# A change to a kernel

A Trainium2 kernel in Tile. Each change is traced through the code before it is run; then its result is given, and at the end why.

## The inputs

From the reference program:

~~~python
D_MODEL = 1024
BATCH = 1
SEQ = 256
DEPTH = 1
D_RNN = 1024
RNN_BLOCKS = 16
RNN_BW = D_RNN // RNN_BLOCKS
CONV_W = 4
LRU_C = 8.0
N_HEADS = 16
N_KV = 4
HEAD_DIM = 64
GROUP = N_HEADS // N_KV
WINDOW = 128
BLOCK_Q = 128
Q_DIM = N_HEADS * HEAD_DIM
KV_DIM = N_KV * HEAD_DIM
N_EXPERTS = 32
TOP_K = 4
D_FF = 1024
SWIGLU_LIMIT = 7.0
SWIGLU_ALPHA = 1.702
MOE_BLOCK = 128
EPS = 1e-6
SPLITS = (D_RNN, D_RNN, Q_DIM, KV_DIM, KV_DIM, D_MODEL, D_MODEL)
D_IN = sum(SPLITS)
kernel_name = "hybrid_rglru_swa_sink_moe_block"
_drawn_inputs = setup_inputs
def setup_inputs(seed: int = 0) -> dict:
    key = jax.random.key(seed)
    ks = jax.random.split(key, 24)
    f32 = jnp.float32
    L = DEPTH
    def nrm(k, shape, scale):
        return jax.random.normal(k, shape, f32) * scale
    def gain(k, shape):
        return 1.0 + 0.05 * jax.random.normal(k, shape, f32)
    u = jax.random.uniform(ks[12], (L, D_RNN), f32, 0.9, 0.999)
    sig = u ** (1.0 / LRU_C)
    rg_lambda = jnp.log(sig) - jnp.log1p(-sig)
    return {
        "x": nrm(ks[0], (BATCH, SEQ, D_MODEL), 1.0),
        "c": nrm(ks[1], (BATCH, D_MODEL), 1.0),
        "w_ada": nrm(ks[2], (L, D_MODEL, 6 * D_MODEL), 0.5 * D_MODEL ** -0.5),
        "b_ada": nrm(ks[3], (L, 6 * D_MODEL), 0.02),
        "norm_pre_mix": gain(ks[4], (L, D_MODEL)),
        "norm_post_mix": gain(ks[5], (L, D_MODEL)),
        "norm_pre_ffn": gain(ks[6], (L, D_MODEL)),
        "norm_post_ffn": gain(ks[7], (L, D_MODEL)),
        "w_in": nrm(ks[8], (L, D_MODEL, D_IN), D_MODEL ** -0.5),
        "b_in": nrm(ks[9], (L, D_IN), 0.02),
        "conv_w": nrm(ks[10], (L, CONV_W, D_RNN), CONV_W ** -0.5),
        "conv_b": nrm(ks[11], (L, D_RNN), 0.02),
        "rg_w_a": nrm(ks[13], (L, RNN_BLOCKS, RNN_BW, RNN_BW), RNN_BW ** -0.5),
        "rg_b_a": nrm(ks[14], (L, D_RNN), 0.02),
        "rg_w_x": nrm(ks[15], (L, RNN_BLOCKS, RNN_BW, RNN_BW), RNN_BW ** -0.5),
        "rg_b_x": nrm(ks[16], (L, D_RNN), 0.02),
        "rg_lambda": rg_lambda,
        "attn_sinks": nrm(ks[17], (L, N_HEADS), 0.5),
        "w_o_rnn": nrm(ks[18], (L, D_RNN, D_MODEL), D_RNN ** -0.5),
        "w_o_attn": nrm(ks[19], (L, Q_DIM, D_MODEL), Q_DIM ** -0.5),
        "w_out": nrm(ks[20], (L, D_MODEL, D_MODEL), D_MODEL ** -0.5),
        "router_w": nrm(ks[21], (L, D_MODEL, N_EXPERTS), D_MODEL ** -0.5),
        "router_b": nrm(ks[22], (L, N_EXPERTS), 0.01),
        "moe_w1": nrm(jax.random.fold_in(ks[23], 0), (L, N_EXPERTS, D_MODEL, 2 * D_FF), D_MODEL ** -0.5),
        "moe_b1": nrm(jax.random.fold_in(ks[23], 1), (L, N_EXPERTS, 2 * D_FF), 0.02),
        "moe_w2": nrm(jax.random.fold_in(ks[23], 2), (L, N_EXPERTS, D_FF, D_MODEL), D_FF ** -0.5),
        "moe_b2": nrm(jax.random.fold_in(ks[23], 3), (L, N_EXPERTS, D_MODEL), 0.02),
    }
def setup_inputs(seed=0):
    import zlib
    import numpy as np
    out = dict(_drawn_inputs(seed))
    spreads = {}
    factors = {'norm_post_ffn': 4.123,
     'rg_b_a': 8.0,
     'rg_b_x': 8.0,
     'attn_sinks': 4.331,
     'router_b': 3.359,
     'moe_b1': 8.0,
     'moe_b2': 8.0}
    for name, (base, spread) in spreads.items():
        noise = np.random.default_rng([zlib.crc32(name.encode()), seed]).standard_normal(out[name].shape)
        drawn = base * np.exp(spread * noise) if base else spread * noise
        out[name] = __import__('jax').numpy.asarray(drawn.astype(out[name].dtype))
    for name, factor in factors.items():
        out[name] = (out[name] * factor).astype(out[name].dtype)
    return out
~~~

## The kernel

This version passes the check below. Parts that the changes do not touch are left out, as marked.

~~~python
import math
from contextlib import ExitStack
import concourse.bass as bass
import concourse.tile as tile
from concourse import mybir
from concourse._compat import with_exitstack
F32 = mybir.dt.float32
F32R = mybir.dt.float32r
I32 = mybir.dt.int32
AF = mybir.ActivationFunctionType
OP = mybir.AluOpType
AX = mybir.AxisListType
ENG = mybir.EngineType
P = 128
D = 1024
S = 256
KC = D // P
NH = 16
# ... lines 19 to 24 stand in the diff
RING = 18
WARM = 5
KW = (2, 2, 1)
NEG = -1.0e30
PLAN = {0: ('', 'g0 s1'), 1: ('', 'h0 c1 s0 c0'), 2: ('A', 'g1 m1 A'), 3: ('R1 A M00 m0', 'h1 A R0 X00'), 4: ('d1 M01', 's3 X01'), 5: ('d0 M02', 'X02 E00 D0 A M10 A'), 6: ('', 'M11 N00 X10 M12'), 7: ('E01 s2 X11 N01', 'X12 T000 A'), 8: ('P00 T010', 'E10 c2 A T011'), 9: ('P01 m2', 'N10 c3 E11'), 10: ('', 'N11 D1 g3 q0 q1 S0 T100'), 11: ('P10 A T110', 'R2 T111 g2 m3'), 12: ('R3 P11', 'h2 A'), 13: ('S1', 'h3 d2 D2 d3 D3 A'), 14: ('', 'q2 S2 q3 y0 S3'), 15: ('A y2', ''), 16: ('y1', 'A'), 17: ('', 'A y3'), 19: ('', 'A A')}
ISSUE = {-1: 'wwaww', 0: 'aw', 2: 'w', 5: 'a', 8: 'aw', 11: 'w', 14: 'aa', 19: 'aw', 21: 'w', 22: 'aw', 28: 'w', 29: 'w', 31: 'w', 33: 'a', 36: 'aa', 37: 'aw', 42: 'w', 43: 'wawwa', 49: 'w', 50: 'w', 52: 'awa', 54: 'w', 60: 'w', 64: 'e', 69: 'ww', 71: 'e', 72: 'e', 74: 'e', 76: 'eee'}
BIG = 3.0e38
VEC = {}
_o = 0
for _n, _w in (("b_ada", 48), ("n_pre_mix", 8), ("n_post_mix", 8), ("n_pre_ffn", 8), ("n_post_ffn", 8),
               ("b_xr", 8), ("b_gr", 8), ("b_q", 8), ("b_k", 2), ("b_ga_r", 8), ("b_ga_a", 8),
# ... lines 36 to 42 left out
def tile_hybrid_block(ctx: ExitStack, tc: tile.TileContext, x_in, c, vecs, rows, w_ada, w_g1, w_qk, w_v, w_gate,
                      w_bd, w_or, w_oa, w_o, w_router, w1, b1, w2, b2, out):
    nc = tc.nc
    consts = ctx.enter_context(tc.tile_pool(name="consts", bufs=1))
    big = ctx.enter_context(tc.tile_pool(name="big", bufs=1))
    ring = ctx.enter_context(tc.tile_pool(name="ring", bufs=RING))
    sm = ctx.enter_context(tc.tile_pool(name="sm", bufs=2))
    psum = ctx.enter_context(tc.tile_pool(name="psum", bufs=1, space=bass.MemoryType.PSUM))
    before_experts = ExitStack()
    tmp = before_experts.enter_context(tc.tile_pool(name="tmp", bufs=5))
    ctx.enter_context(tc.manual_schedule())
    def wtile(src, shape, queue=nc.sync):
        t = ring.tile([P] + list(shape), F32, name="w", tag="w")
        queue.dma_start(out=t, in_=src)
        return t
    def rtile(shape, name):
        return ring.tile([P] + list(shape), F32, name=name, tag="w")
    def t2(shape=(512,), parts=P, name="t2"):
        return tmp.tile([parts] + list(shape), F32, name=name, tag="t2")
    def bank(tag, shape=(512,), parts=P):
        return psum.tile([parts] + list(shape), F32, name="bank_" + tag, tag=tag, bufs={"p": 3, "a": 5}[tag])
    x = big.tile([P, 2, D], F32, name="x", tag="x")
    cs = rtile((2, D), "cs")
    cb, sc_ = cs[:, 0], cs[:, 1]
    nc.sync.dma_start(out=cb, in_=bass.AP(tensor=c.tensor, offset=c.offset, ap=[[0, P], [1, D]]))
    for t in range(2):
        nc.sync.dma_start(out=x[:, t], in_=x_in[:, t])
    wada = [ring.tile([P, 2, D], F32, name="w", tag="w")]
    for n in range(2):
        nc.sync.dma_start(out=wada[0][:, n], in_=w_ada[0, :, n])
    vec = tmp.tile([P, NVEC], F32, name="vec", bufs=1)
    nc.scalar.dma_start(out=vec, in_=vecs)
    def v(name, j=None):
        o, w = VEC[name]
        return vec[:, o:o + w] if j is None else vec[:, o + j:o + j + 1]
    small = consts.tile([P, 8], F32, name="small")
# ... lines 79 to 82 left out
    b = bank("p")
# ... lines 84 to 86 left out
    nc.gpsimd.iota(diff, pattern=[[1, P]], base=0, channel_multiplier=-1, allow_small_or_imprecise_dtypes=True)
    ident = consts.tile([P, P], F32, name="ident")
    nc.vector.tensor_scalar(ident, diff, 0.0, None, op0=OP.is_equal)
    iota = consts.tile([P, S], F32, name="iota")
    nc.gpsimd.iota(iota, pattern=[[1, S]], base=0, channel_multiplier=0, allow_small_or_imprecise_dtypes=True)
    nd = t2((P + S,), name="nd")
    nd0, nd1 = nd[:, :P], nd[:, P:]
    nc.gpsimd.iota(nd0, pattern=[[1, P]], base=0, channel_multiplier=-1, allow_small_or_imprecise_dtypes=True)
    nc.gpsimd.affine_select(out=nd0, in_=nd0, pattern=[[-1, P]], compare_op=OP.is_ge, fill=NEG, base=0,
                            channel_multiplier=1)
    nc.gpsimd.iota(nd1, pattern=[[1, S]], base=-P, channel_multiplier=-1, allow_small_or_imprecise_dtypes=True)
    nc.gpsimd.affine_select(out=nd1, in_=nd1, pattern=[[-1, S]], compare_op=OP.is_ge, fill=NEG, base=P,
                            channel_multiplier=1)
    nc.gpsimd.affine_select(out=nd1, in_=nd1, pattern=[[1, S]], compare_op=OP.is_ge, fill=NEG, base=-1,
                            channel_multiplier=-1)
# ... lines 102 to 104 left out
    lt = consts.tile([P, 4, 8], F32, name="lt")
    ada = consts.tile([P, 48], F32, name="ada")
    junk = rtile((2, D), "junk")
    nc.scalar.activation(junk[:, 0], x[:, 0], AF.Square, accum_out=ssq[:, 0:1])
    nc.vector.scalar_tensor_tensor(junk[:, 1], x[:, 1], 1.0, x[:, 1], op0=OP.mult, op1=OP.mult,
                                   accum_out=ssq[:, 1:2])
    def ada_dot(wt, n, j):
        nc.vector.scalar_tensor_tensor(wt[:, n], wt[:, n], 1.0, sc_, op0=OP.mult, op1=OP.mult,
                                       accum_out=ada[:, j:j + 1])
    rt = sm.tile([P, 2], F32, name="rs")
    nc.scalar.activation(rt, ssq, AF.Sqrt, bias=eps, scale=1.0 / D)
    nc.vector.reciprocal(rt, rt)
    xn = rtile((2, D), "xn")
# ... lines 118 to 121 left out
    for i in range(4):
        b = bank("a", (2, S))
# ... lines 124 to 130 left out
    scb = consts.tile([P, KC], F32, name="scb")
# ... lines 132 to 135 left out
    am = consts.tile([P, 2, KC], F32, name="am")
    xr = big.tile([P, KC, S + 3], F32, name="xr", tag="A")
    nc.vector.memset(xr[:, :, 0:3], 0.0)
    def split(w, pool=True, mid=lambda: None):
        hi, lo = [ring.tile([P, 2 * D], F32R, name=n_, tag="w") for n_ in ("hi", "lo")]
        parts = []
        for h in range(2):
            c_ = slice(h * D, (h + 1) * D)
# ... lines 144 to 146 left out
            (nc.gpsimd if h and pool else nc.vector).tensor_tensor(lo[:, c_], w[:, c_], hi[:, c_], op=OP.subtract)
            parts.append((hi[:, c_], lo[:, c_]))
        return parts
    THREE = ((0, 0), (0, 1), (1, 0))
    def mm3(o, w, z, start, stop, **kw):
        for i, (m, n) in enumerate(THREE):
            nc.tensor.matmul(o, w[m], z[n], start=start and i == 0, stop=stop and i == 2, **kw)
    hTh = big.tile([P, KC, S], F32R, name="hTh", tag="h")
    hTl = ring.tile([P, KC, S], F32R, name="hTl", tag="w")
    def split_h(k):
        nc.scalar.activation(hTh[:, k], hT[k], AF.Copy)
        nc.vector.tensor_tensor(hTl[:, k], hT[k], hTh[:, k], op=OP.subtract)
# ... lines 159 to 172 left out
    g1b = [bank("p") for _ in range(3)] + [bank("a") for _ in range(5)]
# ... lines 174 to 176 left out
    for k in range(KC):
        if k:
            wada.append(rtile((2, D), "w"))
# ... lines 180 to 184 left out
        for h in range(2):
            nc.sync.dma_start(out=wt[:, h * D:(h + 1) * D], in_=w_g1[k, :, h * D:(h + 1) * D])
# ... lines 187 to 193 left out
        if k < PLAIN:
            for f in range(16):
                nc.tensor.matmul(g1(f), wt[:, f * P:(f + 1) * P], hT[k], start=k == 0 and f % 2 == 0, stop=False,
                                 skip_group_check=True)
        else:
            whl = split(wt, mid=lambda: split_h(k))
            for h in range(2):
                for i, (m, n) in enumerate(THREE):
                    for f in range(8):
                        nc.tensor.matmul(g1(8 * h + f), whl[h][m][:, f * P:(f + 1) * P], (hTh, hTl)[n][:, k], start=False,
                                         stop=k == KC - 1 and i == 2, skip_group_check=True)
        if 4 <= k < 4 + PLAIN:
            split_h(k - 4)
    gr = big.tile([P, KC, S], F32, name="gr", tag="gr")
    qT = big.tile([P, KC, S], F32, name="qT", tag="q")
    kT = big.tile([P, 2, S], F32, name="kT", tag="k")
    vv = big.tile([P, 2, S], F32, name="vv", tag="v")
# ... lines 211 to 213 left out
    def mm_pair(w, z, mid, late=False):
        b = bank("p", (2, S))
        turns = [(n, i, k) for n in range(2) for i in range(3) for k in range(KC)]
        if late:
            turns.sort(key=lambda t: t[2])
        for j, (n, i, k) in enumerate(turns):
# ... lines 220 to 222 left out
            nc.tensor.matmul(b[:, n], w[n][m][:, k * P:(k + 1) * P], z[l][:, k],
                             start=k == 0 and i == 0 and (n == 0 or not late), stop=k == KC - 1 and i == 2,
                             skip_group_check=True)
        return b
    def mm_v(w, z, mid):
        mid()
        b = bank("p", (2, S))
# ... lines 230 to 234 left out
    def ev_k(b):
        for n in range(2):
            nc.scalar.activation(kT[:, n], b[:, n], AF.Identity, bias=v("b_k", n))
    def ev_q(i, b):
        for n in range(2):
            f = 2 * i + n
            nc.scalar.activation(qT[:, f], b[:, n], AF.Identity, bias=v("b_q", f), scale=0.125)
# ... lines 242 to 244 left out
    def ev_gate(i, b):
        if i % 4 == 0:
            mgate[i // 4] = big.tile([P, KC, S], F32, name="mgate", tag="A" if i >= 4 else "sgr")
        for n in range(2):
            f = 2 * (i % 4) + n
            nc.scalar.activation(mgate[i // 4][:, f], b[:, n], AF.Tanh, scale=0.5,
                                 bias=v("b_ga_r" if i >= 4 else "b_ga_a", f))
# ... lines 252 to 333 left out
    def att_mm(pr, st):
        blk, gs = STEPS[st]
        n = P * (blk + 1)
        bb = [bank("a", (len(gs), n)) for _ in range(2)]
# ... lines 338 to 367 left out
    def att_exp(pr, half):
        if half == 0:
            nc.scalar.activation(ess[pr], ess[pr], AF.Exp)
        for blk, gs in STEPS:
            t = att_tile(pr, half, blk, gs[0])
            for i, g in enumerate(gs):
                h = half * 4 + g
                nc.scalar.activation(t[:, i], t[:, i], AF.Exp, bias=nms[pr][:, blk, h:h + 1],
                                     accum_out=dens[pr][:, blk, h:h + 1])
# ... lines 377 to 398 left out
    def att_apply(pr, blk):
# ... lines 400 to 405 left out
        if not ya:
            ya.append(big.tile([P, KC, S], F32R, name="ya", tag="q"))
            ya.append(ring.tile([P, KC, S], F32R, name="ya", tag="w"))
# ... lines 409 to 414 left out
    order = [(E // 2 + i) % E for i in range(E)]
    w_in_, whl, w1_first = {}, {}, []
# ... lines 417 to 419 left out
    def issue(point):
        for kind in ISSUE.get(point, ""):
# ... lines 422 to 426 left out
            else:
                m = len(w_in_)
                w_in_[m] = wtile(W[m], (2048,))
# ... lines 430 to 445 left out
    row = tmp.tile([P, NROW], F32, name="row", bufs=1)
    nc.sync.dma_start(out=cb, in_=w_bd)
    nc.sync.dma_start(out=row, in_=bass.AP(tensor=rows.tensor, offset=rows.offset, ap=[[0, P], [1, NROW]]))
    rw = tmp.tile([P, KC, E], F32, name="rw", bufs=1)
# ... lines 450 to 452 left out
    for f in range(8):
        b_ = g1b[f // 2][:, (f % 2) * S:(f % 2 + 1) * S]
        nc.scalar.activation(xr[:, f, 3:], b_, AF.Identity, bias=v("b_xr", f))
    bks = {}
    def run(tasks):
        for task in tasks.split():
# ... lines 459 to 461 left out
            elif kind == "m":
                bks[task] = rnn_mm(*n)
            elif kind == "R":
                rnn_gates(*n, bks.pop("m" + task[1:]))
            elif kind == "M":
                bks[task] = att_mm(*n)
            elif kind == "X":
                att_max(*n, bks.pop("M" + task[1:]))
            elif kind == "T":
                att_turn(n[0], n[1], n[2:])
            else:
                {"s": conv_start, "c": conv, "g": gelu, "h": gelu2, "d": decay, "D": decay2, "q": mult_sqrt, "S": scan,
# ... lines 474 to 478 left out
    def merge_r(i, b):
        if not mgp:
            mgp.extend(big.tile([P, KC, S], F32R, name="mgp", tag=tag) for tag in ("sgr", "gr"))
# ... lines 482 to 486 left out
        nc.vector.tensor_tensor(mgp[1][:, c_], mg[:, c_], mgp[0][:, c_], op=OP.subtract)
# ... lines 488 to 490 left out
    for i in range(22):
        if i == 14:
            mg = big.tile([P, KC, S], F32, name="mg", tag="h")
        mid, after = PLAN.get(i, ("", ""))
# ... lines 495 to 501 left out
    gm, a2, gf, sh2 = ada[:, 16:24], ada[:, 32:40], ada[:, 40:48], ada[:, 24:32]
# ... lines 503 to 505 left out
    def spread(dst, col):
        for i in range(2):
            b = bank("p")
            for n in range(4):
                k = 4 * i + n
                nc.tensor.transpose(b[:, n * P:(n + 1) * P], col[:, k:k + 1].to_broadcast([P, P]), ident)
            nc.scalar.activation(dst(i), b, AF.Copy)
    rws = big.tile([P, 2, D], F32, name="rws", tag="h")
    b2s = [big.tile([E, 512], F32, name="b2s", tag=tag) for tag in ("k", "v")]
    for i in range(2):
        nc.scalar.dma_start(out=b2s[i], in_=b2[:, i * 512:(i + 1) * 512])
    b1t, b1r = [t2() for _ in range(2)], consts.tile([P, 2, 512], F32R, name="b1r")
# ... lines 518 to 520 left out
    sel = consts.tile([P, 64], F32R, name="sel")
    nc.vector.tensor_tensor(sel, ident[:, 0:64], ident[:, 64:128], op=OP.add)
    sel2 = consts.tile([64, E], F32R, name="sel2")
    nc.vector.tensor_tensor(sel2, ident[:64, 0:E], ident[:64, E:2 * E], op=OP.add)
    slot = consts.tile([P, 2], F32, name="slot")
    nc.gpsimd.iota(slot[:, 0:1], pattern=[[0, 1]], base=0, channel_multiplier=1, allow_small_or_imprecise_dtypes=True)
    nc.vector.tensor_scalar(slot[:, 1:2], slot[:, 0:1], float(CAP), -float(CAP), op0=OP.is_ge, op1=OP.mult)
    nc.vector.tensor_tensor(slot[:, 0:1], slot[:, 0:1], slot[:, 1:2], op=OP.add)
    for h in range(2):
        nc.scalar.activation(b1r[:, h], b1t[h], AF.Copy)
        nc.vector.tensor_tensor(b1r[64:, h], b1t[h][64:], b1r[64:, h], op=OP.subtract)
    counts_ = t2((2, P), name="before")
    before, ones = counts_[:, 0], counts_[:, 1]
    nc.gpsimd.iota(before, pattern=[[1, P]], base=0, channel_multiplier=-1, allow_small_or_imprecise_dtypes=True)
    nc.vector.tensor_scalar(before, before, 0.0, None, op0=OP.is_gt)
    nc.vector.memset(ones, 1.0)
    ht = rtile((2, D), "ht")
    h2T = big.tile([P, 2, KC, P], F32, name="h2T", tag="A")
    lg = consts.tile([P, 2, E + 4], F32, name="lg")
    nc.gpsimd.memset(lg[:, :, E:], -BIG)
    top = consts.tile([P, 2, 8], F32, name="top")
    mk = consts.tile([P, 2, E + 4], F32, name="mk")
    gate = consts.tile([P, 2, E], F32, name="gate")
    gslot = consts.tile([P, 4], F32, name="gslot")
    mask = consts.tile([P, 2, E], F32, name="mask")
    pos = consts.tile([P, 2, E], F32, name="pos")
    sums = consts.tile([P, 2, 4], F32, name="sums")
    mixb = {(t, h): bank("a") for t in range(2) for h in range(2)}
# ... lines 549 to 556 left out
    def square(src, t, i):
        j = t2()
        nc.scalar.activation(j, src, AF.Square, accum_out=sums[:, t, i:i + 1])
    def first_half(t, i, e=EPS):
        part = sm.tile([P, 1], F32, name="part")
        nc.vector.tensor_scalar(part, sums[:, t, i:i + 1], 1.0 / D, e, op0=OP.mult, op1=OP.add)
        return part
    def rstd2(t, i, part=None):
        part = first_half(t, i) if part is None else part
        r = sm.tile([P, 1], F32, name="rs2")
        nc.scalar.activation(r, sums[:, t, i + 1:i + 2], AF.Sqrt, bias=part, scale=1.0 / D)
# ... lines 568 to 593 left out
    def turn_h2(t):
        for h in range(2):
            b = bank("p", (4, P))
# ... lines 597 to 602 left out
    def shifts():
        b = bank("p", (E,))
        for k in range(KC):
            nc.tensor.matmul(b, sh2[:, k:k + 1].to_broadcast([P, P]), rw[:, k], start=k == 0, stop=k == KC - 1)
        nc.vector.tensor_tensor(row[:, 272:304], row[:, 272:304], b, op=OP.add)
    def logits(t):
        lb = bank("p", (E,))
# ... lines 610 to 612 left out
    def choose(t, lb):
        nc.vector.tensor_tensor(lg[:, t, :E], lb, row[:, 272:304], op=OP.add)
        nc.vector.max(out=top[:, t], in_=lg[:, t, :E])
        nc.vector.memset(top[:, t, 4:8], -BIG)
        nc.vector.match_replace(out=mk[:, t], in_to_replace=top[:, t], in_values=lg[:, t], imm_value=BIG)
        nc.vector.tensor_scalar(mask[:, t], mk[:, t, :E], 1.0e38, None, op0=OP.is_ge)
    def number(t):
        pb = bank("p", (E,))
# ... lines 621 to 623 left out
        nc.vector.scalar_tensor_tensor(pos[:, t], pb, 1.0, mask[:, t], op0=OP.add, op1=OP.mult)
        nc.vector.tensor_scalar(pos[:, t], pos[:, t], -1.0, None, op0=OP.add)
    def weigh():
        nc.vector.tensor_scalar(nv, top[:, :, 0], -1.0, None, op0=OP.mult)
        for t in range(2):
            nc.scalar.activation(gate[:, t], lg[:, t, :E], AF.Exp, bias=nv[:, t:t + 1])
        for t in range(2):
            nc.vector.scalar_tensor_tensor(gate[:, t], gate[:, t], 1.0, mask[:, t], op0=OP.mult, op1=OP.mult,
                                           accum_out=den_g[:, t:t + 1])
        nc.vector.reciprocal(den_g, den_g)
        for t in range(2):
            nc.vector.tensor_scalar(gate[:, t], gate[:, t], den_g[:, t:t + 1], None, op0=OP.mult)
    xgs = {}
    hts = []
    def split_tokens():
        hth = big.tile([P, 2, D], F32R, name="hth", tag="q")
        htl = ring.tile([P, 2, D], F32R, name="htl", tag="w")
        for t in range(2):
            nc.scalar.activation(hth[:, t], ht[:, t], AF.Copy)
            nc.gpsimd.tensor_tensor(htl[:, t], ht[:, t], hth[:, t], op=OP.subtract)
# ... lines 644 to 650 stand in the diff
            for t in range(2):
                slots(b, t, pms[:, t])
            xgs[b] = (big.tile([P, KC, 4, CAP], F32, name="xg", tag="A" if b % 2 else "gr"), pms)
        xg, pms = xgs[b]
        if ps is None:
            ps = bank("p", (2, 4 * CAP))
        for n in range(2):
            f = 2 * i + n
            parts = hts or [ht]
            for t in ts:
                for j, z in enumerate(parts):
                    nc.tensor.matmul(ps[:, n], z[:, t, f * P:(f + 1) * P], pms[:, t].rearrange("p a b -> p (a b)"),
                                     start=t == 0 and n == 0 if len(ts) == 1 else t == 0 and j == 0,
                                     stop=t == 1 and j == len(parts) - 1, skip_group_check=len(ts) == 1)
        if ts[-1] == 1:
            for n in range(2):
# ... lines 667 to 672 stand in the diff
            for t in range(2):
                w_out(t, range(2 * i - 44, 2 * i - 42))
        if i == 22:
            shifts()
            spread(lambda i: rws[:, 0, halves(i)], gm)
        if i == 23:
            spread(lambda i: rws[:, 1, halves(i)], a2)
            nc.scalar.activation(warm, eps, AF.Sqrt)
    def keep_warm(n):
        for _ in range(n):
            nc.tensor.matmul(warm_b, ident, rws[:, 0, halves(0)], start=True, stop=True)
    b0 = order[0] // 4
    pm0 = t2((2, 4, CAP))
# ... lines 686 to 690 left out
    warm_b = bank("a")
# ... lines 692 to 696 left out
    slots(b0, 0, pm0[:, 0])
    xgs[b0] = (None, pm0)
# ... lines 699 to 701 left out
    pss = [gather(b0, i, (0,), bank("a", (2, 4 * CAP))) for i in range(2)]
    choose(1, lb)
    number(1)
    pss += [gather(b0, i, (0,), bank("a", (2, 4 * CAP))) for i in range(2, 4)]
    slots(b0, 1, pm0[:, 1])
    xgs[b0] = (big.tile([P, KC, 4, CAP], F32, name="xg", tag="A" if b0 % 2 else "gr"), pm0)
    gather(b0, 0, (1,), pss[0])
    nb = bank("p", (E,))
    for t in range(2):
        nc.tensor.matmul(nb, ones, mask[:, t], start=t == 0, stop=t == 1)
    cnt = consts.tile([P, E], F32, name="cnt")
    nc.vector.tensor_copy(cnt, nb)
# ... lines 714 to 719 stand in the diff
        rank = t3("ys", (n,))
# ... lines 721 to 726 stand in the diff
        nc.vector.max(out=jobs[:, 8:16], in_=rank)
        nc.vector.tensor_scalar(job_e, jobs, -1.0, float(n), op0=OP.mult, op1=OP.add)
        nc.vector.tensor_scalar(job_s, job_e, float(E), None, op0=OP.is_ge)
        nc.vector.tensor_scalar(job_4e, job_e, float(2 * E), None, op0=OP.is_ge)
        nc.vector.tensor_tensor(job_s, job_s, job_4e, op=OP.add)
        nc.vector.scalar_tensor_tensor(job_e, job_s, -float(E), job_e, op0=OP.mult, op1=OP.add)
        nc.vector.tensor_scalar(job_e, job_e, float(E - 1), None, op0=OP.min)
        nc.vector.tensor_scalar(job_s, job_s, 1.0, float(CAP), op0=OP.add, op1=OP.mult)
        nc.vector.tensor_scalar(job_4e, job_e, 4.0, None, op0=OP.mult)
        nc.vector.tensor_copy(job_i[:, 0], jobs[0:1])
        nc.vector.tensor_copy(job_i[:, 1], job_e[0:1])
    before_experts.close()
    tmp2 = ctx.enter_context(tc.tile_pool(name="tmp2", bufs=1))
    def t3(tag, shape=(512,), dtype=F32):
# ... lines 741 to 749 stand in the diff
            if k == KC - 1:
                for i, o in enumerate(bb):
                    hs = bias(i)
                    for j, (m, z) in enumerate(hs):
                        nc.tensor.matmul(o, m.rearrange("p a b -> p (a b)"), z, start=False, stop=False)
            for i, o in enumerate(bb):
                for q in range(2):
                    c0 = i * D + q * 512
                    nc.tensor.matmul(o[q * CAP:(q + 1) * CAP], xk(k), w1t[k][:, c0:c0 + 512], start=k == 0,
# ... lines 759 to 768 stand in the diff
        nc.vector.scalar_tensor_tensor(li, li, 1.0, gl, op0=OP.add, op1=OP.mult)
        nc.vector.tensor_tensor(li, li, s, op=OP.mult)
        return li
    def turned(li):
        n = li.shape[-1] // P
        ps = bank("p", (n, P))
        for j in range(n):
            nc.tensor.transpose(ps[:, j], li[:, j * P:(j + 1) * P], ident)
        return ps
    def turn(li, aT):
        nc.scalar.activation(aT, turned(li), AF.Copy)
    def second(aT, w2t, ks=range(KC), y=None):
        y = y or bank("a")
        for k in ks:
            for q in range(2):
                nc.tensor.matmul(y[q * CAP:(q + 1) * CAP], aT[:, k % 4, k // 4 * CAP:(k // 4 + 1) * CAP],
                                 w2t[k // 2][:, k % 2, q * 512:(q + 1) * 512], start=k == 0, stop=k == KC - 1)
        return y
    def gated(y, G):
        hi, lo = [tmp2.tile([P, 512], F32R, name="ys", tag=tag, bufs=1) for tag in ("ys", "gl")]
        nc.scalar.activation(hi, y, AF.Copy, scale=G[1])
        nc.vector.scalar_tensor_tensor(lo, y, G[1], hi, op0=OP.mult, op1=OP.subtract)
        return hi, lo
    def combine(G, ys, ts=range(2)):
        for t in ts:
            b = [bank("p") for _ in range(2)]
            for i in (1, 0):
                for q in range(2):
                    qs = slice(q * CAP, (q + 1) * CAP)
                    nc.tensor.matmul(b[q], G[0][qs, t * P:(t + 1) * P], ys[i][qs], start=i == 1, stop=i == 0)
            for q in range(2):
                d = ff[:, t, halves(q)]
                nc.vector.tensor_tensor(d, d, b[q], op=OP.add)
    bt = consts.tile([64, 2, S], F32R, name="bt")
    def rows_turned():
        ps = bank("p", (2, S), 64)
        for i, z in enumerate((pos, gate)):
            for t in range(2):
                z2 = t3("gl", (2, E))
                nc.vector.tensor_copy(z2, z[:, t, None, :].to_broadcast([P, 2, E]))
                nc.tensor.transpose(ps[:, i, t * P:(t + 1) * P], z2.rearrange("p a b -> p (a b)"), ident)
        gT = t3("pm", (S,))
        nc.vector.tensor_copy(gT[:E], ps[:E, 1])
        nc.scalar.activation(bt, ps, AF.Copy)
        nc.vector.tensor_tensor(bt[E:, 1], ps[E:, 1], bt[E:, 1], op=OP.subtract)
        nc.vector.tensor_scalar(bt[E:, 0], ps[E:, 0], 0.0, None, op0=OP.mult)
        return gT
    def spots0(row_of, i=0, G=None, first_slot=None):
        ps = bank("p", (2, S))
        nc.tensor.matmul(ps, row_of.to_broadcast([64, P]), bt, start=True, stop=True)
        if G is None:
            G = tmp2.tile([P, S], F32R, name="G", tag="G", bufs=1)
        g = gslot[:, i:i + 1]
        if first_slot is None:
            nc.vector.tensor_scalar(G, ps[:, 0], slot[:, 0:1], None, op0=OP.is_equal)
        else:
            nc.vector.tensor_scalar(G, ps[:, 0], first_slot, slot[:, 0:1], op0=OP.subtract, op1=OP.is_equal)
        nc.vector.scalar_tensor_tensor(t3("pg", (S,)), G, 1.0, ps[:, 1], op0=OP.mult, op1=OP.mult,
                                       accum_out=g)
        return G, g
    def bias2(gT):
        for t in range(2):
            for h in range(2):
# ... lines 832 to 853 stand in the diff
    w1ts[e] = w1_load(e)
    bb = None
    xk = lambda e: lambda k: xgs[e // 4][0][:, k, e % 4]
    gather(b0, 1, (1,), pss[1])
    b1_ = bias1(e)
    bb = first(xk(e), w1ts[e], b1_, range(0, 2))
    gather(b0, 2, (1,), pss[2])
    bb = first(xk(e), w1ts[e], b1_, range(2, 4), bb)
    gather(b0, 3, (1,), pss[3])
    bb = first(xk(e), w1ts[e], b1_, range(4, 8), bb)
    weigh()
    act[e] = swiglu(bb)
    rest = lambda: None
    for n in range(1, E - 1):
        p_, e = order[n - 1], order[n]
# ... lines 869 to 877 stand in the diff
            bb = first(xk(e), w1ts[e], b1_, range(1, 4), bb)
            tail = rtile((2048,), "tail")
# ... lines 880 to 904 stand in the diff
    w1ts[e], w2ts[p_], w2ts[e] = w1_load(e), w2_load(p_), w2_load(e)
    b1_ = bias1(e)
    bb = first(xk(e), w1ts[e], b1_, range(0, 1))
# ... lines 908 to 924 stand in the diff
        w1t, w2t = job_w, [t_.rearrange("p (a f) -> p a f", a=2) for t_ in job_w[:4]]
        for k in range(KC):
            nc.gpsimd.dma_start(out=w1t[k], in_=w1[bass.ds(e, 1), k].rearrange("o p f -> (o p) f"))
        eq, at = t3("pg", (E,)), sm.tile([P, 2], F32, name="at")
        nc.vector.tensor_scalar(eq, iota[:, :E], job_e[:, j:j + 1], None, op0=OP.is_equal)
        for t in range(2):
# ... lines 931 to 952 stand in the diff
        aT = t3("aT", (4, P))
        turn(swiglu(bb), aT)
        G = spots0(row_of, first_slot=job_s[:, j:j + 1])
        combine(G, gated(second(aT, w2t, y=job_b[2]), G))
    def left(j):
        return nc.values_load(job_i[:, 0, j:j + 1], engines=working, min_val=0, max_val=3 * E,
                              skip_runtime_bounds_check_because="the rank of a pair")
    with tc.If(left(0) > 0):
        job(0)
        for j in range(1, JOBS):
            with tc.If(left(j) > 0):
                job(j)
    act[e] = swiglu(bb)
    nc.scalar.activation(warm, eps, AF.Sqrt)
    y = second(aT_p, w2ts[p_], range(0, 2), bank("p"))
    aT_e = t3("aT", (4, P))
    turn(act[e], aT_e)
    y = second(aT_p, w2ts[p_], range(2, 4), y)
    fb = {(t, h): bank("a") for t in range(2) for h in range(2)}
    for (t, h), b in fb.items():
        nc.tensor.matmul(b, ident, ff[:, t, halves(h)], start=True, stop=False, skip_group_check=True)
    def combine_last(G, ys, stop):
        for i, t, h in ((0, 0, 0), (0, 0, 1), (0, 1, 0), (1, 0, 0), (1, 0, 1), (0, 1, 1), (1, 1, 0), (1, 1, 1)):
            qs = slice(h * CAP, (h + 1) * CAP)
            nc.tensor.matmul(fb[t, h], G[0][qs, t * P:(t + 1) * P], ys[i][qs], start=False, stop=stop and i == 1,
                             skip_group_check=True)
    ys = gated(second(aT_p, w2ts[p_], range(4, 8), y), Gs[0])
    y = second(aT_e, w2ts[e], range(0, 2), bank("p"))
    combine_last(Gs[0], ys, False)
    combine_last(Gs[1], gated(second(aT_e, w2ts[e], range(2, 8), y), Gs[1]), True)
    os, junk = [rtile((2, 2, 512), n_) for n_ in ("os", "junk")]
    def out_square(t, h):
        nc.scalar.activation(junk[:, t, h], fb[t, h], AF.Square, accum_out=sums[:, t, h:h + 1])
# ... lines 986 to 1011 left out
def kernel(**inputs):
# ... lines 1013 to 1024 left out
    cut = np.cumsum([0, D, D, D, 256, 256, D, D])
# ... lines 1026 to 1028 left out
    def pairs(w):
        n = w.shape[1] // 256
        return w.reshape(KC, P, n, 2, P).transpose(2, 1, 3, 0, 4)
    ada_order = [j for k in range(8) for j in (k, 8 + k)] + list(range(16, 48))
    w_ada = a["w_ada"].T.reshape(48, P, D)[ada_order].reshape(24, 2, P, D).transpose(0, 2, 1, 3)
# ... lines 1034 to 1038 left out
    bd = np.stack([a[n].reshape(KC, 2, 64, 64).transpose(1, 2, 0, 3).reshape(P, KC, 64)
                   for n in ("rg_w_a", "rg_w_x")], axis=1).reshape(P, D)
    apart = lambda z: np.concatenate([z[..., 0::2], z[..., 1::2]], axis=-1)
    arrays = {
        "x": a["x"].reshape(2, P, D).transpose(1, 0, 2),
# ... lines 1044 to 1054 left out
        "w_o": a["w_out"].reshape(4, 2, P, D).transpose(0, 2, 1, 3).reshape(4, P, 2 * D),
        "w_router": a["router_w"].reshape(KC, P, E).transpose(1, 0, 2),
        "w1": apart(a["moe_w1"]).reshape(E, KC, P, 2 * D),
        "b1": apart(a["moe_b1"]).reshape(4 * E, 512),
        "w2": a["moe_w2"].reshape(E, 4, 2, P, D).transpose(0, 1, 3, 2, 4),
# ... lines 1060 to 1063 left out
    args = [nc.dram_tensor(k, z.shape, F32, kind="ExternalInput").ap() for k, z in arrays.items()]
    args.append(nc.dram_tensor("out_0_dram", (S, D), F32, kind="ExternalOutput").ap())
# ... lines 1066 to 1069 left out
~~~

## The check

Each version is built for the chip and then run in the instruction-level simulator with its race detector on. The run must end, and the outputs must be finite and agree with the reference within bounds. A version can fail by a data race, a semaphore race, a deadlock, NaN or inf, wrong values, a read of memory that it has not written, or a refusal by the build. The simulator fills memory that was never written with NaN and refuses most reads of bytes that still belong to an earlier tile. Tile gives a tile its slot at its first write; tiles of one tag take their slots in the order in which the code first writes them, while other ready work may be reordered; a deadlock over slots is found when the kernel is built. The race detector takes semaphore waits and drains, with what follows from them, as order. Queue order serves between TensorE's matmuls and transposes, except in the row-tile case below; on another engine it does not order a compute instruction's write after an earlier compute instruction's read, whatever the distance. It also counts as data races, when nothing orders them, two engines on one PSUM bank and 32-partition quadrant, reads included; two matmuls from different row tiles of one tiling mode into one bank and quadrant; and two Pool instructions in which different Q7 cores both read or both write the same 16 partitions, the cores being counted from each operand's start partition. A wait on an engine's compute instruction covers its earlier compute instructions. Most reads of SBUF or PSUM bytes last written under another tensor's name are refused, padding included.

## Change 1, to the kernel above

~~~diff
--- before.py
+++ after.py
@@ -19,6 +19,7 @@
 E = 32
 CAP = 64
 JOBS = 15
+WIDE = 20
 EPS = 1e-6
 LIMIT = 7.0
 ALPHA = 1.702
@@ -644,7 +645,7 @@
         hts.extend((hth, htl))
     def slots(b, t, out):
         nc.vector.tensor_tensor(out, iota[:, None, 0:CAP].to_broadcast([P, 4, CAP]),
-                                pos[:, t, 4 * b:4 * b + 4, None].to_broadcast([P, 4, CAP]), op=OP.is_equal)
+                                (pos if b == b0 else posw)[:, t, 4 * b:4 * b + 4, None].to_broadcast([P, 4, CAP]), op=OP.is_equal)
     def gather(b, i, ts=range(2), ps=None):
         if b not in xgs:
             pms = t3("pm", (2, 4, CAP), F32R)
@@ -667,6 +668,20 @@
                 f = 2 * i + n
                 nc.scalar.activation(xg[:, f].rearrange("p e s -> p (e s)"), ps[:, n], AF.Identity, bias=sh2[:, f:f + 1])
         return ps
+    def gather_by(at, xg):
+        pms = t3("pm", (2, CAP), F32R)
+        for t in range(2):
+            nc.vector.tensor_scalar(pms[:, t], iota[:, :CAP], at[:, t:t + 1], None, op0=OP.is_equal)
+        ps = bank("p", (KC, CAP))
+        turns = [(f, t, z_) for f in range(KC) for t in range(2) for z_ in hts]
+        for i, (f, t, z_) in enumerate(turns):
+            nc.tensor.matmul(ps[:, f], z_[:, t, f * P:(f + 1) * P], pms[:, t], start=i == 0, stop=i == len(turns) - 1,
+                             skip_group_check=True)
+        nc.vector.tensor_tensor(xg, ps, sh2[:, :, None].to_broadcast([P, KC, CAP]), op=OP.add)
+    def gather_more(e, xg):
+        at = sm.tile([P, 2], F32, name="at")
+        nc.vector.tensor_scalar(at, posw[:, :, e], float(CAP), None, op0=OP.subtract)
+        gather_by(at, xg)
     for i in range(22, 26):
         step(i, None)
         if i < 24:
@@ -714,6 +729,35 @@
     jobs = consts.tile([P, 16], F32, name="jobs")
     job_e, job_4e, job_s = [consts.tile([P, 16], F32, name=n_) for n_ in ("job_e", "job_4e", "job_s")]
     job_i = consts.tile([1, 2, 16], I32, name="job_i")
+    swap = consts.tile([P, 4, E], F32, name="swap")
+    z, not_wide, tab, tab4 = [swap[:, i] for i in range(4)]
+    tab_i = consts.tile([1, E], I32, name="tab_i")
+    by = consts.tile([P, 4], F32, name="by")
+    posw = consts.tile([P, 2, E], F32, name="posw")
+    sel2w = consts.tile([64, E], F32R, name="sel2w")
+    over = consts.tile([P, 1], F32, name="over")
+    nc.vector.memset(over, float(CAP))
+    def swap_wide():
+        key, junk = t3("gl", (E,)), t3("ys", (E,))
+        w = order[WIDE]
+        nc.vector.scalar_tensor_tensor(key, cnt, float(E), iota[:, :E], op0=OP.mult, op1=OP.subtract)
+        nc.vector.memset(key[:, 4 * b0:4 * b0 + 4], -BIG)
+        nc.vector.max(out=top[:, 0], in_=key)
+        nc.vector.tensor_scalar(z, key, top[:, 0, 0:1], None, op0=OP.is_equal)
+        nc.vector.tensor_scalar(not_wide, z, -1.0, 1.0, op0=OP.mult, op1=OP.add)
+        nc.vector.tensor_scalar(z[:, w:w + 1], z[:, w:w + 1], -1.0, None, op0=OP.add)
+        def dot(a, b, out):
+            nc.vector.scalar_tensor_tensor(junk[:a.shape[0]], a, 1.0, b, op0=OP.mult, op1=OP.mult, accum_out=out)
+            nc.vector.tensor_scalar(out, out, -1.0, None, op0=OP.mult)
+        dot(iota[:, :E], z, by[:, 0:1])
+        nc.vector.scalar_tensor_tensor(tab, z, by[:, 0:1], iota[:, :E], op0=OP.mult, op1=OP.add)
+        nc.vector.tensor_copy(tab_i, tab[0:1])
+        nc.vector.tensor_scalar(tab4, tab, 4.0, None, op0=OP.mult)
+        for t in range(2):
+            dot(pos[:, t], z, by[:, t + 1:t + 2])
+            nc.vector.scalar_tensor_tensor(posw[:, t], z, by[:, t + 1:t + 2], pos[:, t], op0=OP.mult, op1=OP.add)
+        dot(sel2, z[:64], by[:64, 3:4])
+        nc.vector.scalar_tensor_tensor(sel2w, z[:64], by[:64, 3:4], sel2, op0=OP.mult, op1=OP.add)
     def list_jobs():
         v, n = t3("gl", (3, E)), 3 * E
         flat = v.rearrange("p a b -> p (a b)")
@@ -721,6 +765,7 @@
         nc.vector.tensor_scalar(rank, iota[:, :n], -1.0, float(n), op0=OP.mult, op1=OP.add)
         for r in range(3):
             nc.vector.tensor_scalar(v[:, r], cnt, float(CAP * (r + 1)), None, op0=OP.is_gt)
+        nc.vector.tensor_tensor(v[:, 0], v[:, 0], not_wide, op=OP.mult)
         nc.vector.tensor_tensor(flat, flat, rank, op=OP.mult)
         nc.vector.max(out=jobs[:, 0:8], in_=flat)
         nc.vector.match_replace(out=rank, in_to_replace=jobs[:, 0:8], in_values=flat, imm_value=0.0)
@@ -741,9 +786,25 @@
         return tmp2.tile([P] + list(shape), dtype, name=tag, tag=tag, bufs=1)
     picks = {}
     def pick(e):
-        picks[e] = tmp2.tile([P, 2, 2, CAP], F32R, name="pick", tag="pick", bufs=2)
+        picks[e] = tmp2.tile([P, 2, 2, CAP], F32R, name="pick", tag="pick", bufs=1)
         nc.gpsimd.tensor_copy(picks[e].rearrange("p a b s -> p (a b) s"),
                               sel[:, 4 * e % 64:4 * e % 64 + 4, None].to_broadcast([P, 4, CAP]))
+    for_bias = consts.tile([P, 8], F32, name="for_bias")
+    nc.gpsimd.iota(for_bias, pattern=[[CAP, 2], [-1, 4]], base=0, channel_multiplier=1,
+                   allow_small_or_imprecise_dtypes=True)
+    high = consts.tile([P, 2], F32, name="high")
+    nc.gpsimd.iota(high[:, 0:1], pattern=[[0, 1]], base=0, channel_multiplier=1, allow_small_or_imprecise_dtypes=True)
+    nc.vector.tensor_scalar(high[:, 1:2], high[:, 0:1], float(CAP), -float(CAP), op0=OP.is_ge, op1=OP.mult)
+    nc.vector.tensor_scalar(for_bias, for_bias, high[:, 1:2], None, op0=OP.add)
+    nc.vector.tensor_scalar(high[:, 1:2], high[:, 0:1], float(E), -float(E), op0=OP.is_ge, op1=OP.mult)
+    nc.vector.tensor_tensor(high[:, 0:1], high[:, 0:1], high[:, 1:2], op=OP.add)
+    turn_of = [0]
+    def bias_by(four, picked=None):
+        if picked is None:
+            turn_of[0] += 1
+            picked = big.tile([P, 8, CAP], F32R, name="pick", tag=("k", "v")[turn_of[0] % 2])
+        nc.vector.tensor_scalar(picked, for_bias[:, :, None].to_broadcast([P, 8, CAP]), four, None, op0=OP.is_equal)
+        return lambda i: [(picked[:, 4 * h + 2 * i:4 * h + 2 * i + 2], b1r[:, h]) for h in range(2)]
     def first(xk, w1t, bias, ks=range(KC), bb=None):
         bb = bb or (bank("a"), bank("a"))
         for k in ks:
@@ -759,10 +820,12 @@
                                      stop=k == KC - 1)
         return bb
     def bias1(e):
+        if e // 4 != b0:
+            return bias_by(tab4[:, e:e + 1])
         pick(e)
         return lambda i: [(picks[e][:, i], b1r[:, e // 16])]
-    def swiglu(bb):
-        gl, s, li = t3("gl"), t3("ys"), t3("li")
+    def swiglu(bb, li=None):
+        gl, s, li = t3("gl"), t3("ys"), t3("li") if li is None else li
         nc.vector.tensor_scalar(gl, bb[0], LIMIT, None, op0=OP.min)
         nc.scalar.activation(s, gl, AF.Sigmoid, scale=ALPHA)
         nc.vector.tensor_scalar(li, bb[1], LIMIT, -LIMIT, op0=OP.min, op1=OP.max)
@@ -832,22 +895,29 @@
                 b = bank("p")
                 nc.tensor.matmul(b, gT[:E, t * P:(t + 1) * P], b2s[h], start=True, stop=True)
                 nc.scalar.activation(ff[:, t, halves(h)], b, AF.Copy)
+    def by_place(e, w, form):
+        if e // 4 == b0:
+            return lambda k: w[e, k]
+        f = nc.values_load(tab_i[:, e:e + 1], engines=[ENG.SP], min_val=0, max_val=E - 1,
+                           skip_runtime_bounds_check_because="a permutation of the experts")
+        return lambda k: w[bass.ds(f, 1), k].rearrange(form)
     def w1_load(e, spaces=()):
-        ts = w1_first if e == order[0] else []
+        ts, src = w1_first if e == order[0] else [], by_place(e, w1, "o p f -> (o p) f")
         for k in range(len(ts), KC):
             if k < KC - len(spaces):
-                ts.append(wtile(w1[e, k], (2 * D,)))
+                ts.append(wtile(src(k), (2 * D,)))
             else:
                 t = big.tile([P, 2 * D], F32, name="w", tag=spaces[k - KC])
-                nc.sync.dma_start(out=t, in_=w1[e, k])
+                nc.sync.dma_start(out=t, in_=src(k))
                 ts.append(t)
         return ts
     def w2_load(e):
-        ts = [wtile(w2[e, k], (2, D)) for k in range(3 if e == order[-1] else 4)]
+        src = by_place(e, w2, "o p a f -> (o p) a f")
+        ts = [wtile(src(k), (2, D)) for k in range(3 if e == order[-1] else 4)]
         if e == order[-1]:
             ts.append(rtile((2, D), "w"))
             for i in range(2):
-                nc.sync.dma_start(out=ts[3][:, i], in_=w2[e, 3, :, i])
+                nc.sync.dma_start(out=ts[3][:, i], in_=src(3)[:, i])
         return ts
     act, w1ts, w2ts = {}, {}, {}
     e = order[0]
@@ -869,9 +939,11 @@
         if n == 1:
             gT = rows_turned()
             split_tokens()
+            swap_wide()
             list_jobs()
         w1ts[e] = w1_load(e, ("sgr", "h", "A") if n == 1 else ())
         b1_ = bias1(e)
+        wide1, wide2 = n == WIDE, n == WIDE + 1
         bb = first(xk(e), w1ts[e], b1_, range(0, 1))
         rest()
         if n == E - 2:
@@ -880,25 +952,49 @@
             gfr = tail[:, :D].rearrange("p (a b) -> p a b", a=2)
             spread(lambda i: gfr[:, i], gf)
             Gt = tmp2.tile([P, 2, S], F32R, name="G", tag="pm", bufs=1)
-            Gs = [spots0(sel2[:, f:f + 1], 2 + i, Gt[:, i]) for i, f in enumerate(order[-2:])]
+            Gs = [spots0(sel2w[:, f:f + 1], 2 + i, Gt[:, i]) for i, f in enumerate(order[-2:])]
             aT_p = tail[:, D:D + 512].rearrange("p (a b) -> p a b", a=4)
             bb = first(xk(e), w1ts[e], b1_, range(4, 8), bb)
+        elif wide1:
+            more_bb = first(lambda k: more_x[:, k], w1ts[e], b1_, range(0, 1))
+            for k in range(1, KC):
+                bb = first(xk(e), w1ts[e], b1_, (k,), bb)
+                more_bb = first(lambda k: more_x[:, k], w1ts[e], b1_, (k,), more_bb)
         else:
             bb = first(xk(e), w1ts[e], b1_, range(1, 8), bb)
         w2ts[p_] = w2_load(p_)
         aT = t3("aT", (4, P))
         turn(act[p_], aT)
-        G = spots0(sel2[:, p_:p_ + 1])
+        if wide2:
+            turn(more_act, more_aT)
+        row_of = sel2[:, p_:p_ + 1] if p_ // 4 == b0 else sel2w[:, p_:p_ + 1]
+        G = spots0(row_of)
+        if wide2:
+            more_G = spots0(row_of, 1, tmp2.tile([P, S], F32R, name="G", tag="pick", bufs=1), over)
         act[e] = swiglu(bb)
+        if wide1:
+            more_act = swiglu(more_bb, more_act)
         if n == 1:
             ff = big.tile([P, 2, D], F32, name="ff", tag="h")
             bias2(gT)
-        ys = gated(second(aT, w2ts[p_]), G)
+        if wide2:
+            y = more_y = None
+            for k in range(KC):
+                y, more_y = second(aT, w2ts[p_], (k,), y), second(more_aT, w2ts[p_], (k,), more_y)
+            combine(more_G, gated(more_y, more_G))
+        else:
+            y = second(aT, w2ts[p_])
+        ys = gated(y, G)
         if n < E - 4:
             for i in (0, 1) if n == 1 else (n % 4,):
                 gather(order[n - n % 4 + 4] // 4, i)
         if n == E - 2:
             turn(act[e], aT_p)
+        if n == WIDE - 1:
+            more = big.tile([P, 3, 512], F32, name="more", tag="sgr")
+            more_x, more_act, more_aT = more[:, 0].rearrange("p (a b) -> p a b", a=KC), more[:, 1], \
+                more[:, 2].rearrange("p (a b) -> p a b", a=4)
+            gather_more(order[WIDE], more_x)
         combine(G, ys, ts=(0,))
         rest = lambda G=G, ys=ys: combine(G, ys, ts=(1,))
     p_, e = order[-2:]
@@ -908,17 +1004,9 @@
     rest()
     bb = first(xk(e), w1ts[e], b1_, range(1, 8), bb)
     working = [ENG.PE, ENG.Activation, ENG.DVE, ENG.Pool]
+    job_pick = big.tile([P, 8, CAP], F32R, name="pick", tag="k" if turn_of[0] % 2 else "v")
     job_b = [bank("a") for _ in range(3)]
     job_w = [rtile((2 * D,), "w") for _ in range(KC)]
-    for_bias = consts.tile([P, 8], F32, name="for_bias")
-    nc.gpsimd.iota(for_bias, pattern=[[CAP, 2], [-1, 4]], base=0, channel_multiplier=1,
-                   allow_small_or_imprecise_dtypes=True)
-    high = consts.tile([P, 2], F32, name="high")
-    nc.gpsimd.iota(high[:, 0:1], pattern=[[0, 1]], base=0, channel_multiplier=1, allow_small_or_imprecise_dtypes=True)
-    nc.vector.tensor_scalar(high[:, 1:2], high[:, 0:1], float(CAP), -float(CAP), op0=OP.is_ge, op1=OP.mult)
-    nc.vector.tensor_scalar(for_bias, for_bias, high[:, 1:2], None, op0=OP.add)
-    nc.vector.tensor_scalar(high[:, 1:2], high[:, 0:1], float(E), -float(E), op0=OP.is_ge, op1=OP.mult)
-    nc.vector.tensor_tensor(high[:, 0:1], high[:, 0:1], high[:, 1:2], op=OP.add)
     def job(j):
         e = nc.values_load(job_i[:, 1, j:j + 1], engines=[ENG.Pool], min_val=0, max_val=E - 1,
                            skip_runtime_bounds_check_because="limited to the last expert")
@@ -931,22 +1019,11 @@
             nc.vector.scalar_tensor_tensor(t3("li", (E,)), eq, 1.0, pos[:, t], op0=OP.mult, op1=OP.mult,
                                            accum_out=at[:, t:t + 1])
         nc.vector.tensor_scalar(at, at, job_s[:, j:j + 1], None, op0=OP.subtract)
-        pms = t3("gl", (2, CAP), F32R)
-        for t in range(2):
-            nc.vector.tensor_scalar(pms[:, t], iota[:, :CAP], at[:, t:t + 1], None, op0=OP.is_equal)
-        ps = bank("p", (KC, CAP))
-        turns = [(f, t, z) for f in range(KC) for t in range(2) for z in hts]
-        for i, (f, t, z) in enumerate(turns):
-            nc.tensor.matmul(ps[:, f], z[:, t, f * P:(f + 1) * P], pms[:, t], start=i == 0, stop=i == len(turns) - 1,
-                             skip_group_check=True)
         xg = t3("aT", (KC, CAP))
-        nc.vector.tensor_tensor(xg, ps, sh2[:, :, None].to_broadcast([P, KC, CAP]), op=OP.add)
+        gather_by(at, xg)
         row_of = sm.tile([64, 1], F32R, name="row_of")
         nc.vector.tensor_scalar(row_of, high[:64, 0:1], job_e[:64, j:j + 1], None, op0=OP.is_equal)
-        picked = t3("gl", (8, CAP), F32R)
-        nc.vector.tensor_scalar(picked, for_bias[:, :, None].to_broadcast([P, 8, CAP]), job_4e[:, j:j + 1], None,
-                                op0=OP.is_equal)
-        bias = lambda i: [(picked[:, 4 * h + 2 * i:4 * h + 2 * i + 2], b1r[:, h]) for h in range(2)]
+        bias = bias_by(job_4e[:, j:j + 1], job_pick)
         bb = first(lambda k: xg[:, k], w1t, bias, bb=job_b[:2])
         for k in range(4):
             nc.gpsimd.dma_start(out=w2t[k], in_=w2[bass.ds(e, 1), k].rearrange("o p a f -> (o p) a f"))
~~~

### Trace

1. Hunks in order.
 - Constant `WIDE = 20`.
 - `slots`: reads `posw` instead of `pos` when `b != b0`.
 - New `gather_by` (tmp2 tag "pm", one "p" bank) and `gather_more` (an `sm` tile `at`).
 - New consts `swap`, `tab_i`, `by`, `posw`, `sel2w`, `over`; `swap_wide` (tags "gl", "ys").
 - `list_jobs`: rank-0 row multiplied by `not_wide`.
 - `pick`: bufs 2 to 1; `for_bias`/`high` moved earlier; `bias_by` (big tags "k"/"v").
 - `bias1`, and `swiglu` with an optional output.
 - `by_place`: SP register loads; `w1_load`, `w2_load` use it.
 - Loop: wide1 (n=20), wide2 (n=21), `more` (big tag "sgr", 6 KiB).
 - Tail: `job_pick`; `job` calls `gather_by` and `bias_by`; its own `pms` from "gl" is gone.

2. Swap arithmetic. E=32, so `order[0]=16`, `b0=4`, `order[20]=4`, `order[21]=5`. With f the widest expert outside 16..19, z first is one-hot at f, and `not_wide` is taken from it before `z[:, w]` drops by 1. Then z is +1 at f and -1 at w=4. `dot(iota, z)` gives f-w, negated w-f. `tab` at f is f+(w-f)=w, and at w is w-(w-f)=f. If f==w, z is all zero and `tab` is the identity. The same formula swaps columns of `pos` and `sel2`. The key `cnt*E - iota` is distinct for every expert, so `is_equal` marks one only. Right.

3. Are the new names written before they are read? `swap_wide()` runs at n=1 after `rows_turned`. The first `posw` read by `slots` comes from `gather` at n=1 for block `order[4]//4=5`, later in that trip. `tab4` and `tab_i` are first needed at n=4, since places 16..19 satisfy `e // 4 == b0`. `by[:64,3:4]` is written by `dot` before use. `junk[:a.shape[0]]` covers 64 rows for the last dot. Every new two-input VectorE operation starts at partition 0. Closed.

4. Could the SP register loads block the queue? `by_place` at n=4 makes SP wait for `tab_i`, written by VectorE at n=1. What precedes it on SP (weights for places 16..19) needs nothing from later places. The rearranges `"o p f -> (o p) f"` and `"o p a f -> (o p) a f"` match those in `job`, and `src(3)[:, i]` is [128, 1024]. No cycle there.

5. Bias selection. `for_bias` at (h, j) is 64h - j + p mod 64, so equality with 4e picks row 4e+j in half h of `b1r`. Tile [128,8,64] fp32 is 2 KiB, the size of `kT`/`vv`. `turn_of` is 1 at n=4 (tag "v"), 2 at n=5 ("k"), and 28 at n=31 ("k"). `b2s`, the previous holders, are last read in `bias2` at n=1. `job_pick` takes "v" because 28 is even, the slot of n=30's tile, whose matmuls are already issued. The n=31 tile in "k" is read by `first(..., range(1, 8), bb)` before the jobs. Closed.

6. Single-buffered "pick". Place 16's tile is read by `range(4, 8)` before the loop; place 17's is written at n=1 after that. Each next one only waits for earlier matmuls. At n=21 `more_G` takes the slot: 256 fp32, 1 KiB, the same size. Closed.

7. Wide trips and banks. "a" has 5. At n=20 `bb` and `more_bb` take 4 and `y` the fifth; at n=21 `bb` 2, `y` 1, `more_y` 1. `more` at n=19 reuses "sgr", last held by a weight tile of n=1 (8 KiB, k=5 through `spaces[-3]`). It is read as `more_x` at n=20, written as `more_act` at n=20 and read at n=21. `combine(more_G, ...)` reads "ys"/"gl" before `gated(y, G)` takes those slots again. Closed.

8. Tag "pm" in the loop. `gather_by` does `pms = t3("pm", (2, CAP), F32R)`, and `t3` gives `bufs=1`. At n=19, `gather(order[20] // 4, 3)` is the fourth and last gather of block 1 (n%4=3), so the block's `pms` has no reader left when `gather_more` writes its own. The next block's tile comes at n=20, after those matmuls. At n=1, `gT` (also "pm") is last read by `bias2`, which is called before the two `gather` calls. All in-loop uses close.

9. Tag "pm" in the tail: who holds that slot when `job` calls `gather_by(at, xg)`? At n = E-2 = 30 the code runs `Gt = tmp2.tile([P, 2, S], F32R, name="G", tag="pm", bufs=1)`, and `Gs` holds `Gt[:, 0]` and `Gt[:, 1]`, written in `spots0`. No `gather` follows at n=30, because of `if n < E - 4`. So `Gt` owns the only "pm" slot from n=30 on.

10. When is `Gt` last read? After the jobs: `combine_last(Gs[0], ys, False)` and `combine_last(Gs[1], ..., True)` use `G[0][qs, t * P:(t + 1) * P]` as the stationary operand. Both stand below `with tc.If(left(0) > 0): job(0)`. The old `job` took `pms` from `t3("gl", ...)`, whose holders are short-lived there; the new one goes through "pm".

11. Follow it. In `job(0)`, the first write of `pms` (`nc.vector.tensor_scalar(pms[:, t], ...)`) needs the "pm" slot, so it waits for the release of `Gt`. That release depends on all accessors of `Gt`, among them the TensorE matmuls of `combine_last`. Can those run before the job? The If block is a discrete unit, and the code is under `manual_schedule()`, so TensorE meets the job's matmuls first, and they read this `pms`. Even apart from that order, `combine_last` accumulates into `fb`, which is opened with `ident` times `ff`, and `ff` is updated by the job's `combine`. So the job waits for `Gt`, and `Gt`'s readers wait for the job: a cycle. It does not depend on the data, since the slot is assigned whether or not the branch would be taken.

12. Could an earlier refusal come first? Space: the new consts take about 1.1 KiB, and the "pick" slot gives back 1 KiB; `job_pick`, `more` and the picks reuse existing slots. `for_bias` and `high` are only moved. The SP register allocation over some 56 loads is not printed; nothing shown limits it. No operand found breaks an engine rule: Pool touches only SBUF, and F32R outputs come from VectorE and ScalarE as before.

13. Weighing. The swap, the bias selection, the wide pass and the SP loads all close. The one fault is the `pms` of `gather_by` in "pm" while `Gt` still lives there, with its readers behind the jobs. It holds on every schedule, and the slot allocation finds it when the kernel is built. The forecast is a deadlock.

Verdict before the run: it deadlocks (chance of passing: 4 in 100).

### Result

The version deadlocked.

~~~text
DeadlockException: Deadlock detected!
Tile pm_7521 (needed by I-7500, BassTileConditionalBlock from kernel.py::1037) is waiting for a slot of tag 'pm' (without tag= or offset=, a tile's tag is its name) of pool 'tmp2' (bufs=1); all of that tag's slots are held by G_7294.
If the tiles on a line above must be live at the same time, raise bufs= for their tag or give some of them another tag.
  line 1143, in kernel: with tile.TileContext(nc) as tc:
~~~

## Trying a fix

Steps 9 to 11 of the trace found this: pm_7521 is the `pms` of `gather_by`, needed by the If block I-7500, and G_7294 is `Gt`. The repair must let `job` use a slot free there; "gl" is, as in the old `job`, but not at n=19, where `ys` holds it.

~~~diff
--- before.py
+++ after.py
@@ -669,6 +669,6 @@
                 nc.scalar.activation(xg[:, f].rearrange("p e s -> p (e s)"), ps[:, n], AF.Identity, bias=sh2[:, f:f + 1])
         return ps
-    def gather_by(at, xg):
-        pms = t3("pm", (2, CAP), F32R)
+    def gather_by(at, xg, tag="pm"):
+        pms = t3(tag, (2, CAP), F32R)
         for t in range(2):
             nc.vector.tensor_scalar(pms[:, t], iota[:, :CAP], at[:, t:t + 1], None, op0=OP.is_equal)
@@ -1021,5 +1021,5 @@
         nc.vector.tensor_scalar(at, at, job_s[:, j:j + 1], None, op0=OP.subtract)
         xg = t3("aT", (KC, CAP))
-        gather_by(at, xg)
+        gather_by(at, xg, "gl")
         row_of = sm.tile([64, 1], F32R, name="row_of")
         nc.vector.tensor_scalar(row_of, high[:64, 0:1], job_e[:64, j:j + 1], None, op0=OP.is_equal)
~~~

The last "gl" holder before the jobs is `lo` of n=30, read by `rest()` above them; inside a job the matmuls read `pms` before `swiglu` takes "gl" again. `gather_more` keeps "pm". The tile is 512 bytes in a 2 KiB slot, so no space is added. What remains is a fault that the deadlock hid, in the 56 register loads on SP, the wide trips or `job_pick` first written inside the If; the recount finds none. Chance of passing: 77 in 100.

The patched version passed the check.

The run confirms that the slot cycle is gone and that no second fault stood behind it for this check; the patched version was not run on a chip. The patch cures the fault for the check. It keeps the shared helper, the swap and the wide pass, and inside a job only returns `pms` to sharing "gl" with the later tiles of that tag.

## Why change 1 failed

The rule, from the message and the tile pool's tag sharing: a tile whose tag has no free slot waits until a holder is released, and release depends on all of that holder's accessors, those after a conditional block included. Before the change the job's `pms = t3("gl", (2, CAP), F32R)` kept clear of "pm", so `Gt` could stay there across the jobs.

On a chip. The build stops while the instructions are being ordered, so no program exists and nothing reaches a chip.

The trace in hindsight. The forecast was right, and steps 9 to 11 decided it.

One side remark is false. Step 12 says "F32R outputs come from VectorE and ScalarE as before"; Pool also writes them, in `nc.gpsimd.tensor_copy(picks[e]...` and `nc.gpsimd.tensor_tensor(htl[:, t], ...`.

Recounted and sound: 28 calls of `bias_by` through `bias1` (n=4 to 31), besides the one in each job, 56 register loads, 1044 bytes of new consts before padding.

Step 12's view of SP registers rests on unprinted allocation, and step 4's of the SP queue on lines partly left out. The pass of the patched version settles both for this check, with the swap, the wide pass and the bias tiles.

To carry over. When tile code becomes a shared helper, check at each call site whether a slot of the helper's tag can come free. It cannot when every holder still has a reader that must run after the new tile's first write, as a reader below the conditional block that holds that write does here.
